# A change to a kernel

A Trainium2 kernel in Tile. Each change is traced through the code before it is run; then its result is given, and at the end why.

## The inputs

From the reference program:

~~~python
D_MODEL = 1024
BATCH = 1
SEQ = 1024
DEPTH = 1
PLE_DIM = 256
GLA_HEADS = 4
GLA_DK = D_MODEL // 2 // GLA_HEADS
GLA_DV = D_MODEL // GLA_HEADS
GLA_GATE_RANK = 16
GLA_GATE_TEMP = 16.0
GLA_CHUNK = 64
DSA_HEADS = 16
DSA_HEAD_DIM = D_MODEL // DSA_HEADS
DSA_LATENT = 128
IDX_HEADS = 8
IDX_DIM = 64
TOPK_MAX = 256
Q_BLOCK = 128
D_FF = 2816
CONV_W = 3
LN_EPS = 1e-5
DEEPNORM_ALPHA = (2.0 * DEPTH) ** 0.25
DEEPNORM_BETA = (8.0 * DEPTH) ** -0.25
SPLIT_SIZES = (
    GLA_HEADS * GLA_DK,
    GLA_HEADS * GLA_DK,
    GLA_HEADS * GLA_DV,
    GLA_HEADS * GLA_DV,
    GLA_GATE_RANK,
    DSA_HEADS * DSA_LATENT,
    DSA_LATENT,
    IDX_HEADS * IDX_DIM,
    IDX_DIM,
    IDX_HEADS,
    2 * D_MODEL,
)
IN_COLS = sum(SPLIT_SIZES)
kernel_name = 'hybrid_gla_dsa_convffn_block'
_first_inputs = setup_inputs
_narrow_inputs = setup_inputs
~~~

The reference program's inputs, by name, type and shape:

~~~text
x: float32 [1, 1024, 1024]
p: float32 [1, 1, 1024, 256]
w_in: float32 [1, 1024, 7896]
w_gla_gate_up: float32 [1, 16, 512]
b_gla_gate: float32 [1, 512]
g_gla_norm: float32 [1, 1024]
w_gla_proj: float32 [1, 1024, 1024]
g_ckv_norm: float32 [1, 128]
w_uv: float32 [1, 16, 128, 64]
w_dsa_proj: float32 [1, 1024, 1024]
w_out: float32 [1, 1024, 1024]
ln1_g: float32 [1, 1024]
ln1_b: float32 [1, 1024]
w_up: float32 [1, 1024, 5632]
conv_w: float32 [1, 3, 5632]
conv_b: float32 [1, 5632]
w_down: float32 [1, 2816, 1024]
ln2_g: float32 [1, 1024]
ln2_b: float32 [1, 1024]
w_ple: float32 [1, 256, 1024]
w_ple_gate: float32 [1, 1024, 1024]
ln3_g: float32 [1, 1024]
ln3_b: float32 [1, 1024]
~~~

## The kernel

This version passes the check below. Parts that the changes do not touch are left out, as marked.

~~~python
from contextlib import ExitStack
import concourse.bass as bass
import concourse.tile as tile
from concourse import mybir
from concourse.masks import make_identity
from concourse._compat import with_exitstack
F32 = mybir.dt.float32
F32R = mybir.dt.float32r
F16 = mybir.dt.float16
BF16 = mybir.dt.bfloat16
AF = mybir.ActivationFunctionType
ALU = mybir.AluOpType
PSUM = bass.MemoryType.PSUM
DRAM = bass.MemoryType.DRAM
P = 128
L = 1024
D = 1024
NT = L // P
KT = D // P
HALF = 512
GH, DK, DV, RANK = 4, 128, 256, 16
DH, DC, DHD = 16, 128, 64
IH, ID = 8, 64
TOPK = 256
PLE = 256
FF = 2816
NF = FF // P
EPS = 1e-5
ALPHA = 2.0 ** 0.25
C_GQ, C_GK, C_GV, C_GR, C_GA = 0, 512, 1024, 2048, 3072
C_DQ, C_CKV, C_IQ, C_IK, C_IW, C_GATE = 3088, 5136, 5264, 5776, 5840, 5848
NEG = -3.0e38
TAKEN = -3.4e38
@with_exitstack
def hybrid_block(ctx: ExitStack, tc: tile.TileContext, x, p, w_in, w_gate_up, b_gate, g_gla, w_gla,
# ... lines 36 to 38 left out
    V, S, G, T = nc.vector, nc.scalar, nc.gpsimd, nc.tensor
    tap = tap or (lambda name, ap: None)
    x, p, out = x[0], p[0, 0], out[0]
    def kview(w):
        return w.rearrange("(kt p) c -> p kt c", p=P)
    win_v, wgla_v, wdsa_v, wout_v = (kview(w[0]) for w in (w_in, w_gla, w_dsa, w_out))
    wup_v, wdown_v, wpg_v = (kview(w[0]) for w in (w_up, w_down, w_ple_gate))
    def pool(name, bufs=1, space=bass.MemoryType.SB, stack=ctx, **kw):
        return stack.enter_context(tc.tile_pool(name=name, bufs=bufs, space=space, reuse_waits="tile", **kw))
    cp = pool("const")
    wp = pool("wstream")
    apool = pool("acta", 4)
    dp = ctx.enter_context(tc.tile_pool(name="scratch", bufs=1, space=DRAM))
    PS = {}
    def psum_banks(stack, tag, **kw):
        for name, bufs in kw.items():
            PS[name] = pool(f"ps_{tag}_{name}", bufs, PSUM, stack)
    ident = cp.tile([P, P], F32, name="ident")
    make_identity(nc, ident)
    mhalf = cp.tile([P, 16], F32, name="mhalf")
    G.memset(mhalf, -0.5)
    ones1 = cp.tile([P, 1], F32, name="ones1")
    G.memset(ones1, 1.0)
    early = cp.tile([P, 1], F32, name="early")
    S.activation(early, ones1, AF.Copy)
    uid = [0]
    with tc.tile_pool(name="ps_warm", bufs=1, space=PSUM, reuse_waits="tile") as wps:
        warm = wps.tile([P, P], F32, name="warm")
        for _ in range(16):
            T.transpose(warm, ident, ident)
    def turn_tile(dst, src):
        T.transpose(dst, src, ident)
    def nm(s):
        uid[0] += 1
        return f"{s}_{uid[0]}"
    def bank(kind="mm", shape=(P, HALF)):
        return PS[kind].tile(list(shape), F32, name=nm(kind), tag=kind)
    def hi_of(dst, src, eng, scale=1.0):
        if eng == "A":
            S.activation(dst, src, AF.Copy, scale=scale)
        else:
            (V if eng == "V" else G).tensor_scalar(dst, src, scale, 0.0, ALU.mult, ALU.add)
    def lo_of(dst, src, hi, eng):
        (G if eng == "G" else V).tensor_tensor(out=dst, in0=src, in1=hi.bitcast(F32), op=ALU.subtract)
    def split(hi, lo, src, eh="A", el="V"):
        hi_of(hi, src, eh)
        lo_of(lo, src, hi, el)
    WX = {"more": None, "n": 0}
    def wparts():
        if WX["more"] is None:
            return wp, 4
        WX["n"] += 1
        return (wp, 4) if WX["n"] % 6 in (1, 2, 3, 4) else (WX["more"], 2)
    def wload(view, kt0, nkt, cols, eh="A", el="G", after=None):
        n = sum(b - a for a, b in cols)
        per, sub = 1024 // n, 512 // n
        out_ = []
        for k0 in range(0, nkt, per):
            nk = min(per, nkt - k0)
            raw = wp.tile([P, 1024], F32, name=nm("wr"), tag="wr", bufs=2)
            rv = raw[:, :nk * n].rearrange("p (k c) -> p k c", k=nk)
            o = 0
            with ExitStack() if after is None else tc.issue_after(after.ins):
                for a, b in cols:
                    nc.sync.dma_start(rv[:, :, o:o + b - a], view[:, kt0 + k0:kt0 + k0 + nk, a:b])
                    o += b - a
            for s0 in range(0, nk, sub):
                ns = min(sub, nk - s0)
                pl, nb = wparts()
                hi = pl.tile([P, 512], F32R, name=nm("wh"), tag="wh", bufs=nb)
                lo = pl.tile([P, 512], F32R, name=nm("wl"), tag="wl", bufs=nb)
                split(hi[:, :ns * n], lo[:, :ns * n], raw[:, s0 * n:(s0 + ns) * n], eh, el[len(out_) % len(el)])
                out_.append((hi[:, :ns * n].rearrange("p (k c) -> p k c", k=ns),
                             lo[:, :ns * n].rearrange("p (k c) -> p k c", k=ns), k0 + s0))
        return out_
    def each_k(units):
        for wh, wl, k0 in units:
            for k in range(wh.shape[1]):
                yield wh[:, k], wl[:, k], k0 + k
    def big(pl, tag):
        return [(pl.tile([P, KT, HALF], F32R, name=nm(tag + "h"), tag=tag),
                 pl.tile([P, KT, HALF], F32R, name=nm(tag + "l"), tag=tag)) for _ in range(2)]
    def mm(ps, l, r, start, stop):
        T.matmul(ps, lhsT=l, rhs=r, start=start, stop=stop)
    def mm3(ps, l, r, start, stop):
        mm(ps, l[0], r[0], start, False)
        mm(ps, l[0], r[1], False, False)
        mm(ps, l[1], r[0], False, stop)
    def fm_half(units, src, h, ps):
        for wh, wl, k in each_k(units):
            mm3(ps, (wh, wl), (src[h][0][:, k], src[h][1][:, k]), k == 0, k == KT - 1)
    def tok(src, t):
        h, l = src[t // 4]
        s = slice((t % 4) * P, (t % 4 + 1) * P)
        return h[:, :, s], l[:, :, s]
    def tm_tile(units, lhs, ps, nk=KT):
        for wh, wl, k in each_k(units):
            mm3(ps, (lhs[0][:, k], lhs[1][:, k]), (wh, wl), k == 0, k == nk - 1)
    def rsqrt_of(dst, src, scale, eps, n):
        G.tensor_scalar(dst, src, scale, eps, ALU.mult, ALU.add)
        G.tensor_tensor(out=dst, in0=dst, in1=mhalf[:, :n], op=ALU.pow)
    def quad(a):
        return a.rearrange("p (a b) -> p a b", b=P)
    def transpose_in(dst, t, src):
        h, l = tok(dst, t)
        for g in range(2):
            pt = bank("pt", (P, 4, P))
            for k in range(4):
                c = (g * 4 + k) * P
                turn_tile(pt[:, k], src[:, c:c + P])
            split(h[:, g * 4:g * 4 + 4], l[:, g * 4:g * 4 + 4], pt)
    def bcast_row(pl, vec, n, name, **kw):
        t = pl.tile([P, n], F32, name=name, **kw)
        nc.sync.dma_start(t, vec.unsqueeze(0).to_broadcast([P, n]))
        return t
    def merge(*streams):
        order = []
        for i, st in enumerate(streams):
            st, a, b = st if isinstance(st, tuple) else (st, 0.0, 1.0)
            for j, f in enumerate(st):
                order.append((a + (b - a) * (j + 0.5) / len(st), i, j, f))
        for _, _, _, f in sorted(order, key=lambda o: o[:3]):
            f()
    d_tg = [dp.tile([P, L], F32, name=f"d_tg{j}") for j in range(16)]
    d_oa = [dp.tile([P, L], F32, name=f"d_oa{j}") for j in range(8)]
    d_ob = [dp.tile([P, L], F32, name=f"d_ob{j}") for j in range(8)]
    d_ma = [dp.tile([P, L], F32, name=f"d_ma{j}") for j in range(8)]
    def load_fm_steps(dst, pl, tag, src, g):
        def one(k):
            def f():
                if k == 0:
                    dst.append(tuple(pl.tile([P, KT, HALF], F32R, name=nm(tag + x), tag=tag) for x in "hl"))
                raw = wp.tile([P, 1024], F32, name=nm("wr"), tag="wr", bufs=2)
                for i in range(2):
                    nc.sync.dma_start(raw[:, i * HALF:(i + 1) * HALF], src[k + i][:, g * HALF:(g + 1) * HALF])
                rv = raw.rearrange("p (k c) -> p k c", k=2)
                split(dst[-1][0][:, k:k + 2], dst[-1][1][:, k:k + 2], rv, "A", "VG"[k // 2 % 2])
            return f
        return [one(k) for k in range(0, KT, 2)]
    def load_fm(pl, tag, src):
        dst = []
        for g in range(2):
            for f in load_fm_steps(dst, pl, tag, src, g):
                f()
        return dst
    oa = []
    def ya_steps(j, g):
        st = {}
        def part(k0):
            def f():
                if k0 == 0:
                    if True:
                        ya_weights(j)
                    st["ps"] = bank()
                    st["tg"] = YA["pool"].tile([P, L], F32, name=nm("ya"), tag=YA["tag"], bufs=YA["bufs"])[:, :HALF]
                    nc.sync.dma_start(st["tg"], d_tg[j][:, g * HALF:(g + 1) * HALF])
                for wh, wl, k in each_k(YW[j]):
                    if k0 <= k < k0 + 2:
                        mm3(st["ps"], (wh, wl), (oa[g][0][:, k], oa[g][1][:, k]), k == 0, k == KT - 1)
                if k0 == KT - 2:
                    V.scalar_tensor_tensor(st["tg"], st["tg"], 1.0, st["ps"], ALU.add, ALU.mult)
                    nc.sync.dma_start(d_ma[j][:, g * HALF:(g + 1) * HALF], st["tg"])
            return f
        return [part(k0) for k0 in range(0, KT, 2)]
    YW, YA = {}, {}
    def ya_weights(j):
        if j not in YW:
            YW[j] = wload(wgla_v, 0, KT, [(j * P, (j + 1) * P)], "A", "G")
    ya_order = [(0, 0), (1, 0), (2, 0), (0, 1), (1, 1), (2, 1)] + [(j, g) for j in range(3, 8) for g in range(2)]
    yas = ExitStack()
    xT = big(apool, "A")
    with ExitStack() as mix:
        mp = pool("mix", stack=mix)
        cTh = mp.tile([P, L], F32R, name="cTh")
        cTl = mp.tile([P, L], F32R, name="cTl")
        sp = mix.enter_context(ExitStack())
        scp = pool("score", stack=sp)
        score = [scp.tile([P, (t + 1) * P], F32, name=f"score{t}") for t in range(NT)]
        seg1 = mix.enter_context(ExitStack())
        psum_banks(seg1, "a", mm=4, pt=2, sm=2)
        WX["more"] = pool("wmore", stack=seg1)
        LATE_GATES = 4
        gatep = pool("gates", 2, stack=seg1)
        gaS = gatep.tile([64 + RANK, L], F32R, name="gaS", bufs=1)
        wgS = gatep.tile([64 + RANK, GH * DK], F32R, name="wgS", bufs=1)
        reset = gatep.tile([P, HALF // 2], F32, name="reset", bufs=1)
        G.memset(reset, 1.0)
        G.memset(reset.rearrange("p (c k) -> p c k", k=64)[:, :, 0:1], 0.0)
        for q in (gaS, wgS):
            for c in range(0, q.shape[1], 256):
                hi_of(q[:, c:c + 256], reset[:64 + RANK], "G", 0.0)
        HI1, LO, HI2 = (slice(r, r + RANK) for r in (0, 32, 64))
        def gate_half(j, g, w, place):
            st = {}
            def part(k0):
                def f():
                    if k0 == 0:
                        w[j] = w.get(j) or wload(win_v, 0, KT, [(C_GATE + j * P, C_GATE + (j + 1) * P)], "G", "G")
                        st["ps"] = bank()
                    for wh, wl, k in each_k(w[j]):
                        if k0 <= k < k0 + 2:
                            mm3(st["ps"], (wh, wl), (xT[g][0][:, k], xT[g][1][:, k]), k == 0, k == KT - 1)
                    if k0 == KT - 2:
                        tg = place()
                        S.activation(tg, st["ps"], AF.Tanh, scale=0.5)
                        nc.sync.dma_start(d_tg[j][:, g * HALF:(g + 1) * HALF], tg)
                return f
            return [part(k0) for k0 in range(0, KT, 2)]
        def gates(lo, hi, halves=(0, 1)):
            w = {}
            return [f for j in range(lo, hi) for g in halves
                    for f in gate_half(j, g, w, lambda: gatep.tile([P, HALF], F32, name=nm("tg"), tag="tg"))]
        def run(steps):
            for f in steps:
                f()
        with ExitStack() as c1:
            ip = pool("idx", stack=c1)
            xp = pool("xin", 3, stack=c1)
            misc_cols = [(C_CKV, C_CKV + DC), (C_GA, C_GA + RANK), (C_IW, C_IW + IH), (C_IK, C_IK + ID)]
            NM = DC + RANK + IH + ID
            ms = ip.tile([P, NT, NM + ID], F32, name="ms")
            ssq = ip.tile([P, NT], F32, name="ssq")
            sqj = ip.tile([P, DC], F32, name="sqj")
            mu = None
            for t in range(NT):
                xt = xp.tile([P, D], F32, name=nm("xt"), tag="xt", bufs=2)
                for c in ((0, HALF), (HALF, D)) if t == 0 else ((0, D),):
                    nc.sync.dma_start(xt[:, c[0]:c[1]], x[t * P:(t + 1) * P, c[0]:c[1]])
                transpose_in(xT, t, xt)
                if mu is None:
                    mu = wload(win_v, 0, KT, misc_cols, "A", "V")
            for t in range(NT):
                ps = bank("sm")
# ... lines 272 to 276 left out
            iw = ip.tile([P, NT, IH], F32, name="iw")
            V.tensor_scalar(iw, ms[:, :, DC + RANK:DC + RANK + IH], IH ** -0.5 * ID ** -0.5, 0.0,
                            ALU.mult, ALU.add)
            rms = ip.tile([P, NT], F32, name="rms")
            rsqrt_of(rms, ssq, 1.0 / DC, EPS, NT)
            ikh = ip.tile([P, L], F32R, name="ikh")
            ikl = ip.tile([P, L], F32R, name="ikl")
            for g in range(2):
                s = slice(g * HALF, (g + 1) * HALF)
                pt = bank("pt", (P, 4, P))
                for k in range(4):
                    turn_tile(pt[:, k], ms[:, g * 4 + k, NM - ID:])
                split(quad(ikh[:, s]), quad(ikl[:, s]), pt)
            iqs = ip.tile([P, IH, L], F32R, name="iqs")
            for j in range(4):
                un = wload(win_v, 0, KT, [(C_IQ + j * P, C_IQ + (j + 1) * P)], "A", "G")
                for g in range(2):
                    s = slice(g * HALF, (g + 1) * HALF)
# ... lines 295 to 299 left out
                    hi = xp.tile([P, HALF], F32R, name=nm("xh"), tag="xh", bufs=2)
                    S.activation(hi[ID:], ps[ID:], AF.Copy)
                    V.tensor_copy(iqs[:ID, 2 * j + 1, s], hi[ID:].bitcast(F32))
                    V.tensor_tensor(out=iqs[ID:, 2 * j + 1, s], in0=ps[ID:], in1=hi[ID:].bitcast(F32),
                                    op=ALU.subtract)
            for t in range(NT):
                V.scalar_tensor_tensor(ms[:, t, :DC], ms[:, t, :DC], rms[:, t:t + 1], gck, ALU.mult, ALU.mult)
            for g in range(2):
                s = slice(g * HALF, (g + 1) * HALF)
                pt = bank("pt", (P, 4, P))
                for k in range(4):
                    turn_tile(pt[:, k], ms[:, g * 4 + k, :DC])
                split(quad(cTh[:, s]), quad(cTl[:, s]), pt)
                pt = bank("pt", (P, 4, P))
                for k in range(4):
# ... lines 315 to 319 left out
            def score_step(t, h):
                W = (t + 1) * P
# ... lines 322 to 324 left out
                def f():
                    q = iqs[:, h, t * P:(t + 1) * P]
                    for c in range(nch):
                        s = slice(c * cw, (c + 1) * cw)
                        ps = bank("sm" if (t + h) % 2 else "pt")
                        mm(ps[:, :cw], q, ikh[:, s], True, False)
                        mm(ps[:, :cw], q[:ID], ikl[:ID, s], False, True)
                        rl = xp.tile([P, HALF], F32, name=nm("rl"), tag="rl")
                        S.activation(rl[:, :cw], ps[:, :cw], AF.Relu)
                        if h == 0:
                            V.tensor_scalar(sc[:, s], rl[:, :cw], iw[:, t, h:h + 1], 0.0, ALU.mult, ALU.add)
                        else:
                            V.scalar_tensor_tensor(sc[:, s], rl[:, :cw], iw[:, t, h:h + 1], sc[:, s],
                                                   ALU.mult, ALU.add)
                    if h == IH - 1:
                        G.affine_select(sc[:, t * P:], sc[:, t * P:], pattern=[[-1, P]], compare_op=ALU.is_ge,
                                        fill=NEG, base=0, channel_multiplier=1)
                        tap(f"score{t}", sc)
                return f
            raw = wp.tile([P, 1024], F32, name=nm("wr"), tag="wr", bufs=2)
            for r in (HI1, LO, HI2):
                nc.sync.dma_start(raw[r, :GH * DK], w_gate_up[0])
                hi_of(wgS[r], raw[r, :GH * DK], "A")
            lo_of(wgS[HI2], raw[HI2, :GH * DK], wgS[HI2], "G")
            bg = gatep.tile([P, GH], F32, name="bg", bufs=1)
            nc.sync.dma_start(bg, b_gate[0].rearrange("(h p) -> p h", p=P))
            merge([score_step(t, h) for t in range(NT - 1, 1, -1) for h in range(IH)], gates(0, 8))
            for t in range(2):
                G.memset(score[t], 0.0)
                G.affine_select(score[t][:, t * P:], score[t][:, t * P:], pattern=[[-1, P]],
                                compare_op=ALU.is_ge, fill=NEG, base=0, channel_multiplier=1)
        with ExitStack() as c2:
            hp = pool("gla", stack=c2)
            at = [hp.tile([P, 4, P], F32, name=f"at{i}") for i in range(2)]
# ... lines 359 to 361 left out
            def c64(a):
                return a.rearrange("p (c k) -> p c k", k=64)
            def tck(a):
                return a.rearrange("p (t c k) -> p t c k", c=2, k=64)
            def decay(h):
                z = hp.tile([P, L], F32, name=nm("z"), tag="z")
                b = hp.tile([P, L], F32, name=nm("b"), tag="b")
                for g in range(2):
                    s = slice(g * HALF, (g + 1) * HALF)
                    ps = bank()
                    mm(ps, wgS[:, h * DK:(h + 1) * DK], gaS[:, s], True, True)
                    S.activation(z[:, s], ps, AF.Identity, bias=bg[:, h:h + 1])
                V.scalar_tensor_tensor(b, z, -1.0, z, ALU.mult, ALU.min)
                S.activation(b, b, AF.Exp)
                S.activation(b, b, AF.Ln, bias=ones1)
                V.scalar_tensor_tensor(z, z, 0.0, b, ALU.min, ALU.subtract)
                for g in range(4):
                    s = slice(g * HALF // 2, (g + 1) * HALF // 2)
                    V.tensor_tensor_scan(b[:, s], reset, z[:, s], 0.0, ALU.mult, ALU.add)
                tap(f"bcum{h}", b)
                dec = hp.tile([P, NT, 2], F32, name=nm("dec"), tag="dec", bufs=2)
                S.activation(dec, tck(b)[:, :, :, 63], AF.Exp, scale=I16)
                dec2 = hp.tile([P, NT], F32, name=nm("dec2"), tag="dec2", bufs=2)
                V.tensor_tensor(out=dec2, in0=dec[:, :, 0], in1=dec[:, :, 1], op=ALU.mult)
                e1 = hp.tile([P, L], F32, name=nm("E"), tag="E", bufs=2)
                S.activation(e1, b, AF.Exp, scale=I16)
                e2 = hp.tile([P, L], F32, name=nm("E"), tag="E", bufs=2)
                S.activation(e2, b, AF.Exp, scale=-I16)
                G.tensor_tensor(out=c64(z), in0=c64(b)[:, :, 63:64].to_broadcast([P, 16, 64]), in1=c64(b),
                                op=ALU.subtract)
                S.activation(b, z, AF.Exp, scale=I16)
                return dec, dec2, e1, e2, b
            def project(h, dec, e1, e2, e3):
                qx, kx, v, sg = [], [], [], []
                uq = wload(win_v, 0, KT, [(C_GQ + h * DK, C_GQ + (h + 1) * DK)], "G", "G")
                for g in range(2):
                    s = slice(g * HALF, (g + 1) * HALF)
                    ps = bank()
                    fm_half(uq, xT, g, ps)
                    q = hp.tile([P, 4, 3, 64], F32, name=nm("qx"), tag="qx", bufs=3)
# ... lines 402 to 404 left out
                    G.tensor_tensor(out=q[:, :, 1], in0=q[:, :, 2],
                                    in1=dec[:, g * 4:g * 4 + 4, 0:1].to_broadcast([P, 4, 64]), op=ALU.mult)
                    qx.append(q)
                uk = wload(win_v, 0, KT, [(C_GK + h * DK, C_GK + (h + 1) * DK)], "G", "G")
                for g in range(2):
                    s = slice(g * HALF, (g + 1) * HALF)
                    ps = bank()
                    fm_half(uk, xT, g, ps)
                    k = hp.tile([P, 4, 5, 64], F32, name=nm("kx"), tag="kx", bufs=3)
# ... lines 414 to 417 left out
                    G.tensor_tensor(out=k[:, :, 3], in0=k[:, :, 1],
                                    in1=dec[:, g * 4:g * 4 + 4, 1:2].to_broadcast([P, 4, 64]), op=ALU.mult)
                    kx.append(k)
                un = wload(win_v, 0, KT, [(C_GV + h * DV, C_GV + (h + 1) * DV)], "G", "G")
                for g in range(2):
                    vt = hp.tile([P, 4, DV], F32, name=nm("v"), tag="v", bufs=3)
                    for i2 in range(2):
# ... lines 425 to 427 left out
                        S.activation(vt[:, i2 * 2:i2 * 2 + 2], ps, AF.Copy)
                    v.append(vt)
                gg = hp.tile([P, DV], F32, name=nm("gg"), tag="gg")
                nc.sync.dma_start(gg, g_gla[0, h * DV:(h + 1) * DV].unsqueeze(0).to_broadcast([P, DV]))
                G.tensor_scalar(gg, gg, 0.5, 0.0, ALU.mult, ALU.add)
                un = wload(win_v, 0, KT, [(C_GR + h * DV, C_GR + (h + 1) * DV)], "G", "G")
                for g in range(2):
                    st = hp.tile([P, 4, DV], F32, name=nm("sg"), tag="sg", bufs=2)
                    for i2 in range(2):
                        ps = bank(shape=(P, 2, DV))
                        for i in range(2):
                            tm_tile(un, tok(xT, g * 4 + i2 * 2 + i), ps[:, i])
                        sl = st[:, i2 * 2:i2 * 2 + 2]
                        S.activation(sl, ps, AF.Tanh, scale=0.5)
                        V.scalar_tensor_tensor(sl, sl, 1.0, ps, ALU.add, ALU.mult)
                        G.tensor_tensor(out=sl, in0=sl, in1=gg.unsqueeze(1).to_broadcast([P, 2, DV]), op=ALU.mult)
                    sg.append(st)
                return qx, kx, v, sg
            def flat(a):
                return a.rearrange("p a b -> p (a b)")
            def core(h, dec2, qx, kx, v, sg):
                ssq = hp.tile([P, NT], F32, name=nm("gssq"), tag="gssq", bufs=2)
                rst = hp.tile([P, NT], F32, name=nm("grst"), tag="grst", bufs=2)
                prev = None
                for g in range(2):
                    pa = bank("sm", (P, 4, P))
                    for i in range(4):
                        mm(pa[:64, i, :64], kx[g][:, i, 0], qx[g][:, i, 0], True, True)
                        mm(pa[:, i, 64:], flat(kx[g][:, i, 1:3]), qx[g][:, i, 2], True, True)
                    a = at[g]
                    V.tensor_copy(a[:64, :, :64], pa[:64, :, :64])
                    S.activation(a[:, :, 64:], pa[:, :, 64:], AF.Copy)
                    G.affine_select(a[:64, :, :64], a[:64, :, :64], pattern=[[0, 4], [1, 64]],
                                    compare_op=ALU.is_ge, fill=0.0, base=0, channel_multiplier=-1)
                    G.affine_select(a[:, :, 64:], a[:, :, 64:], pattern=[[0, 4], [1, 64]],
                                    compare_op=ALU.is_ge, fill=0.0, base=64, channel_multiplier=-1)
                    pk = bank("pt", (P, 4, P))
                    for i in range(4):
                        turn_tile(pk[:, i], flat(kx[g][:, i, 3:5]))
                    kt = hp.tile([P, 4, P], F32, name=nm("kt"), tag="kt", bufs=1)
                    S.activation(kt, pk, AF.Copy)
                    for i2 in range(2):
                        po = bank("sm", (P, 2, DV))
                        for i in range(2):
                            t = g * 4 + i2 * 2 + i
                            ti = i2 * 2 + i
                            mm(po[:, i], a[:, ti], v[g][:, ti], True, prev is None)
                            if prev is not None:
                                mm(po[:, i], flat(qx[g][:, ti, 0:2]), prev, False, True)
                            if t < NT - 1:
                                pv = bank("pt")
                                mm(pv[:, :DV], kt[:, ti], v[g][:, ti], True, True)
                                st = hp.tile([P, DV], F32, name=nm("st"), tag="st", bufs=2)
                                if prev is None:
                                    V.tensor_copy(st, pv[:, :DV])
                                else:
                                    V.scalar_tensor_tensor(st, prev, dec2[:, t:t + 1], pv[:, :DV],
                                                           ALU.mult, ALU.add)
                                prev = st
                        t0 = g * 4 + i2 * 2
                        of = hp.tile([P, 2, DV], F32, name=nm("of"), tag="of", bufs=2)
                        for i in range(2):
                            S.activation(of[:, i], po[:, i], AF.Square, accum_out=ssq[:, t0 + i:t0 + i + 1])
                        rsqrt_of(rst[:, t0:t0 + 2], ssq[:, t0:t0 + 2], 1.0 / DV, EPS, 2)
                        for i in range(2):
                            V.scalar_tensor_tensor(of[:, i], po[:, i], rst[:, t0 + i:t0 + i + 1],
                                                   sg[g][:, i2 * 2 + i], ALU.mult, ALU.mult)
                        pt = bank("pt", (P, 2, 2, P))
                        for i in range(2):
                            for vh in range(2):
                                turn_tile(pt[:, vh, i], of[:, i, vh * P:(vh + 1) * P])
                        oT = of
                        S.activation(oT.rearrange("p a (b c) -> p a b c", b=2), pt, AF.Copy)
                        for vh in range(2):
                            nc.sync.dma_start(d_oa[h * 2 + vh][:, t0 * P:(t0 + 2) * P], oT[:, vh])
            dec, dec2, e1, e2, e3 = decay(0)
            run(gates(8, 12))
            for h in range(GH):
                pr = project(h, dec, e1, e2, e3)
                d2 = dec2
                if h + 1 < GH:
                    dec, dec2, e1, e2, e3 = decay(h + 1)
                core(h, d2, *pr)
            run(gates(12, 16 - LATE_GATES) + gates(16 - LATE_GATES, 16, (0,)))
        kp = pool("mask", stack=mix, side="right")
        mask = [kp.tile([P, (t + 1) * P], BF16, name=f"mask{t}") for t in range(NT)]
        for t in range(2):
            V.tensor_copy(mask[t], score[t])
        for pair in ((7, 6), (5, 4), (3, 2)):
            for r in range(TOPK // 8):
                for i, t in enumerate(pair):
                    m8 = mp.tile([P, 8], F32, name=nm("m8"), tag=f"m8_{i}", bufs=1)
                    V.max(m8, score[t])
                    V.match_replace(score[t], m8, score[t], TAKEN)
        for t in range(2, NT):
            V.tensor_scalar(mask[t], score[t], TAKEN, NEG, ALU.not_equal, ALU.mult)
# ... lines 524 to 527 left out
        with ExitStack() as c3:
            psum_banks(c3, "b", mm=6, av=2)
            tp = pool("dsa", stack=c3)
            YA.update(pool=tp, tag="pb", bufs=3)
            SC = DC ** -0.5
            PSC = 2.0 ** 15
            U, Q, QW, O, PB, AV = {}, {}, {}, {}, {}, {}
            turned = [None]
            def up_weights(j):
                def f():
                    raw, uvh, uvl = (tp.tile([P, 4 * DHD], F32R if i else F32, name=nm("uv"), tag=f"uv{i}")
                                     for i in range(3))
                    nc.sync.dma_start(raw.rearrange("p (h d) -> p h d", h=4),
                                      w_uv[0, 4 * j:4 * j + 4].rearrange("h c d -> c h d"))
                    split(uvh, uvl, raw, "G", "G")
                    U[j] = [uvh, uvl]
                return f
            def up_value_steps(j):
                def one(s2):
                    def f():
                        ps = bank(shape=(P, 2, 256))
                        for i in range(2):
                            s = slice((s2 * 2 + i) * P, (s2 * 2 + i + 1) * P)
                            mm3(ps[:, i], (cTh[:, s], cTl[:, s]), U[j][:2], True, True)
                        pv = ps.rearrange("p a (h d) -> p (a h) d", h=4)
                        ut = tp.tile([P, 2, 4, 2, DHD], F32R, name=nm("u"), tag="u", bufs=5)
                        U[j].append(ut)
                        u = ut.rearrange("p a h x d -> p (a h) x d")
                        split(u[:, :, 0], u[:, :, 1], pv)
                    return f
                return [one(s2) for s2 in range(4)]
            def proj_weights(h):
                def f():
                    QW[h] = wload(win_v, 0, KT, [(C_DQ + h * DC, C_DQ + (h + 1) * DC)], "G", "G", turned[0])
                return f
            def proj_steps(h, g):
                st = {}
                def part(k0):
                    def f():
                        if k0 == 0:
                            Q[h, g] = tuple(tp.tile([P, HALF], F32R, name=nm("q"), tag=f"q{i}", bufs=2)
                                            for i in range(2))
                            st["ps"] = bank()
                        for wh, wl, k in each_k(QW[h]):
                            if k0 <= k < k0 + 2:
                                mm3(st["ps"], (wh, wl), (xT[g][0][:, k], xT[g][1][:, k]), k == 0, k == KT - 1)
                        if k0 == KT - 2:
                            split(*Q[h, g], st["ps"])
                    return f
                return [part(k) for k in range(0, KT, 2)]
            def logit_steps(h, r):
                def one(i):
                    def f():
                        if i == 0:
                            PB[h, r] = tp.tile([P, 2 * r + 2, 2, 2, P], F16, name=nm("pt"), tag=f"pt{r}")
                        t, g = 2 * r + i, r // 2
                        W = (t + 1) * P
                        nch = 1 if W <= HALF else 2
                        cw = W // nch
                        qs = slice((t - g * 4) * P, (t - g * 4 + 1) * P)
                        pb = tp.tile([P, L], F32, name=nm("pb"), tag="pb", bufs=3)
                        mx = tp.tile([P, 4], F32, name=nm("mx"), tag="mx", bufs=6)
                        for c in range(nch):
                            s = slice(c * cw, (c + 1) * cw)
                            ps = bank()
                            mm3(ps[:, :cw], (Q[h, g][0][:, qs], Q[h, g][1][:, qs]), (cTh[:, s], cTl[:, s]), True, True)
                            V.tensor_tensor_reduce(out=pb[:, s], in0=ps[:, :cw], in1=mask[t][:, s], scale=-SC,
                                                   scalar=-NEG if c == 0 else mx[:, c - 1:c],
                                                   op0=ALU.add, op1=ALU.min, accum_out=mx[:, c:c + 1])
                        S.activation(pb[:, :W], pb[:, :W], AF.Exp, bias=mx[:, nch - 1:nch], scale=-1.0,
                                     accum_out=mx[:, 3:4])
                        V.tensor_scalar(mx[:, 3:4], mx[:, 3:4], 1.0 / PSC, 0.0, ALU.mult, ALU.add)
                        V.reciprocal(mx[:, 3:4], mx[:, 3:4])
                        ab = tp.tile([P, NT, 2, P], F16, name=nm("ab"), tag="ab", bufs=4)
                        S.activation(ab[:, :t + 1, 0], quad(pb[:, :W]), AF.Copy, scale=mx[:, 3:4])
                        V.scalar_tensor_tensor(ab[:, :t + 1, 1], quad(pb[:, :W]), mx[:, 3:4], ab[:, :t + 1, 0],
                                               ALU.mult, ALU.subtract)
                        turned[0] = nc.sync.dma_start(PB[h, r][:, :t + 1, :, i].rearrange("p s x q -> p (s x) q"),
                                                      ab[:, :t + 1].rearrange("p s x k -> p (s x k)"), transpose=True)
                    return f
                return [one(i) for i in range(2)]
            CV = ["G", "VG", "GVG", "VGGG"]
            def value_steps(h, r):
                pieces = {}
                def conv(p):
                    def f():
                        src = PB[h, r]
                        tt = pieces[p] = tp.tile([P, 2, 2, 2, P], F32R, name=nm("tt"), tag="tt", bufs=3)
                        e = CV[r][p]
                        if p < r:
                            hi_of(tt, src[:, 2 * p:2 * p + 2], e)
                        else:
                            hi_of(tt[:, 0], src[:, 2 * p], e)
                            hi_of(tt[:, 1, :, 1], src[:, 2 * p + 1, :, 1], e)
                    return f
                def add(p):
                    def f():
                        if p == 0 and r % 2 == 0:
                            AV[h, r // 2] = bank("av", (P, 4, P))
                        tt = pieces.pop(p)
                        u = U[h // 4][2 + p]
                        for j in range(2):
                            i0 = 1 if p == r and j == 1 else 0
                            av = AV[h, r // 2][:, 2 * (r % 2) + i0:2 * (r % 2) + 2]
                            uj = u[:, j, h % 4].rearrange("p x d -> p (x d)")
                            first, last = p == 0 and j == 0, p == r and j == 1
                            if not first:
                                mm(av[:DHD], uj[:, :DHD], tt[:, j, 1, i0:], False, False)
                            mm(av, uj, tt[:, j, 0, i0:], first, last)
                            if first:
                                mm(av[:DHD], uj[:, :DHD], tt[:, j, 1, i0:], False, False)
                    return f
                def done():
                    rows = slice(DHD * (h % 2), DHD * (h % 2) + DHD)
                    g = r // 2
                    flat_o = tp.tile([P, HALF], F32, name=nm("obs"), tag="obs", bufs=2)[rows]
                    o = quad(flat_o)
                    av = AV.pop((h, g))
                    S.activation(o, av[DHD:], AF.Copy, scale=1.0 / PSC)
                    V.scalar_tensor_tensor(o, av[:DHD], 1.0 / PSC, o, ALU.mult, ALU.add)
                    O[h, g] = flat_o
                steps = []
                for p in range(r + 2):
                    if p <= r:
                        steps.append(conv(p))
                    if p >= 1:
                        steps.append(add(p - 1))
                return steps + [done] * (r % 2)
            def out_step(h, g):
                def f():
                    rows = slice(DHD * (h % 2), DHD * (h % 2) + DHD)
                    with tc.issue_after(turned[0].ins):
                        nc.sync.dma_start(d_ob[h // 2][rows, g * HALF:(g + 1) * HALF], O.pop((h, g)))
                return f
            LA, LB, VA, VB, LAG, PE_, WL, OL = 0.0, 1.0, 0.0, 1.0, 2, 1.8, 5.9, 2.0
            plan = []
            for j in range(4):
                plan.append(([up_weights(j)], 16 * j - 2.0, 16 * j - 2.0))
                plan.append((up_value_steps(j), 16 * j - 1.9 * (j == 0) + 0.7 * (j > 0), 16 * j + 0.0 * (j == 0) + 3.0 * (j > 0)))
            for h in range(DH):
                plan.append(([proj_weights(h)], 4 * h - WL, 4 * h - WL))
                for g in range(2):
                    plan.append((proj_steps(h, g), 4 * h - 2 + 2 * g, 4 * h - 2 + 2 * g + PE_))
                for r in range(4):
                    i = 4 * h + r
                    plan.append((logit_steps(h, r), i + LA, i + LB))
                    plan.append((value_steps(h, r), i + LAG + VA, i + LAG + VB))
                    if r % 2:
                        plan.append(([out_step(h, r // 2)], i + LAG + OL, i + LAG + OL))
            plan.append((load_fm_steps(oa, apool, "A", d_oa, 0), 60.0, 65.0))
            for n in range(LATE_GATES):
                j, w = 16 - LATE_GATES + n, {}
                steps = gate_half(j, 1, w, lambda: tp.tile([P, L], F32, name=nm("tg"), tag="pb", bufs=3)[:, :HALF])
                plan.append((steps, 62 + n, 63 + n))
            merge(*plan)
    WX.update(more=pool("wmore"), n=0)
    bpool = pool("actb", 4)
    seg3 = ExitStack()
    psum_banks(seg3, "c", mm=6, pt=2)
    YA.update(pool=pool("ya", stack=yas), tag="ya", bufs=2)
    for j in range(2):
        ya_weights(j)
    for f in load_fm_steps(oa, apool, "A", d_oa, 1):
        f()
    for jg in ya_order:
        for f in ya_steps(*jg):
            f()
    yas.close()
    with ExitStack() as c1:
        gp = pool("mixg", 2, stack=c1)
        ob = load_fm(bpool, "B", d_ob)
        mT = big(apool, "A")
        for j in range(8):
            tg = gp.tile([P, L], F32, name=nm("tg"), tag="tg")
            nc.sync.dma_start(tg, d_tg[8 + j])
            ma = gp.tile([P, L], F32, name=nm("ma"), tag="ma")
            nc.sync.dma_start(ma, d_ma[j])
            un = wload(wdsa_v, 0, KT, [(j * P, (j + 1) * P)])
            for g in range(2):
                s = slice(g * HALF, (g + 1) * HALF)
                ps = bank()
                fm_half(un, ob, g, ps)
                V.scalar_tensor_tensor(tg[:, s], tg[:, s], 1.0, ps, ALU.add, ALU.mult)
                V.tensor_tensor(out=ma[:, s], in0=ma[:, s], in1=tg[:, s], op=ALU.add)
                hi_of(mT[g][0][:, j], ma[:, s], "A", 0.5)
                V.scalar_tensor_tensor(mT[g][1][:, j], ma[:, s], 0.5, mT[g][0][:, j].bitcast(F32),
                                       ALU.mult, ALU.subtract)
    rp = pool("resid")
    res = rp.tile([P, NT, D], F32, name="res")
    stats = rp.tile([P, NT, 4, 6], F32, name="stats")
    for t in range(NT):
        nc.sync.dma_start(res[:, t], x[t * P:(t + 1) * P, :])
    def load_gb(pl, g, b):
        return [bcast_row(pl, vec[0], D, nm("gb")) for vec in (g, b)]
    def layer_norm(t, nseg, gb, eps, spread=False, cuts=1):
        r = res[:, t]
        mv = rp.tile([P, 4], F32, name=nm("lnmv"), tag="lnmv", bufs=4)
# ... lines 725 to 737 left out
    def tm_phase(groups, weights, matmuls, combine, finish, extra=None):
        late = []
        for gi, (toks, n, per) in enumerate(groups):
            nseg = 1024 // n
            for cb in range(nseg):
# ... lines 743 to 752 left out
                while late:
                    finish(*late.pop(0))
            late = [(t, nseg) for t in toks]
            if extra is not None:
                extra[gi]()
        while late:
            finish(*late.pop(0))
    FOURS = [(range(4), 256, 2), (range(4, 8), 256, 1)]
    x1T = big(bpool, "B")
    with ExitStack() as c1:
        lp = pool("ln1", stack=c1)
        gb1 = load_gb(lp, ln1_g, ln1_b)
        def fin1(t, nseg):
            layer_norm(t, nseg, gb1, EPS, t in (1, 3, 4, 5))
            tap(f"x1_{t}", res[:, t])
            transpose_in(x1T, t, res[:, t])
        tm_phase(FOURS, lambda c, *e: wload(wout_v, 0, KT, [c], *e),
                 lambda un, t, ps: tm_tile(un, tok(mT, t), ps),
                 lambda ps, rv, *_: V.scalar_tensor_tensor(rv, rv, ALPHA, ps, ALU.mult, ALU.add), fin1)
    seg3.close()
    sizes = [4, 4, 4, 4, 4, 2]
    chunks = [(sum(sizes[:i]), sum(sizes[:i + 1])) for i in range(len(sizes))]
    def down_tile(act, un, t, ps, nk):
        s = slice(t * P, (t + 1) * P)
        for wh, wl, k in each_k(un):
            mm3(ps, (act[0][:, k, s], act[1][:, k, s]), (wh, wl), k == 0, k == nk - 1)
    def add_down(ci, rv, ps):
        if ci == 0:
            V.scalar_tensor_tensor(rv, rv, ALPHA, ps, ALU.mult, ALU.add)
        else:
            V.tensor_tensor(out=rv, in0=rv, in1=ps, op=ALU.add)
    with ExitStack() as c1:
        psum_banks(c1, "d", up=2, mm=2, pt=2)
        fp = pool("ffwork", stack=c1)
        cw = fp.tile([P, 3, 2 * NF], F32, name="cw")
        cbias = fp.tile([P, 2 * NF], F32, name="cbias")
        for i in range(3):
            nc.sync.dma_start(cw[:, i], conv_w[0, i].rearrange("(f p) -> p f", p=P))
        nc.sync.dma_start(cbias, conv_b[0].rearrange("(f p) -> p f", p=P))
        def conv(f, halves=False):
            un = wload(wup_v, 0, KT, [(f * P, (f + 1) * P)])
            if halves:
                ps = [bank() for _ in range(2)]
            else:
# ... lines 797 to 800 left out
            c = fp.tile([P, L], F32, name=nm("cv"), tag="cv", bufs=3)
            def taps(a, b, pss, p0):
                S.activation(c[:, a:b], pss[:, a - p0:b - p0], AF.Identity, bias=cbias[:, f:f + 1],
                             scale=cw[:, 2, f:f + 1])
                for d in (1, 2):
                    a0 = max(a, p0 + d)
                    V.scalar_tensor_tensor(c[:, a0:b], pss[:, a0 - d - p0:b - d - p0], cw[:, 2 - d, f:f + 1],
                                           c[:, a0:b], ALU.mult, ALU.add)
            if halves:
                for g in range(2):
                    taps(g * HALF, (g + 1) * HALF, ps[g], g * HALF)
# ... lines 812 to 817 left out
        def down_block(ci, act, cb):
            f0, f1 = chunks[ci]
            cols = (cb * HALF, cb * HALF + HALF)
            un = wload(wdown_v, f0, f1 - f0, [cols])
            for t in range(NT):
                ps = bank()
                down_tile(act, un, t, ps, f1 - f0)
                add_down(ci, res[:, t, cols[0]:cols[1]], ps)
        prev = None
        for ci, (f0, f1) in enumerate(chunks):
            if f1 - f0 == 4:
                act = tuple(apool.tile([P, 4, L], F32R, name=nm("act"), tag="A") for _ in range(2))
            else:
                pair = apool.tile([P, 2, 2, L], F32R, name=nm("act"), tag="A")
# ... lines 832 to 848 left out
    with ExitStack() as c1:
        lp = pool("ln2", stack=c1)
        gb2 = load_gb(lp, ln2_g, ln2_b)
        PL = {}
        def ple_prep():
            pT = PL["p"] = apool.tile([P, 2, 2, L], F32R, name="pT", tag="A")
            for g in range(2):
                raw = lp.tile([P, 1024], F32, name=nm("pr"), tag="pr")
                pin = raw.rearrange("p (t c) -> p t c", t=4)
                nc.sync.dma_start(pin, p[g * HALF:(g + 1) * HALF].rearrange("(t p) c -> p t c", p=P))
                for k in range(2):
                    pt = bank("pt", (P, 4, P))
                    for i in range(4):
                        turn_tile(pt[:, i], pin[:, i, k * P:(k + 1) * P])
                    s = slice(g * HALF, (g + 1) * HALF)
                    split(quad(pT[:, 0, k, s]), quad(pT[:, 1, k, s]), pt)
        def ple_weights():
            wpl = PL["w"] = apool.tile([P, 2, 2, D], F32R, name="wpl", tag="A")
            for k in range(2):
                raw = (lp if k == 0 else wp).tile([P, 1024], F32, name=nm("wr"), tag="wr" if k else "pr", bufs=1 + k)
                nc.sync.dma_start(raw, w_ple[0, k * P:(k + 1) * P, :])
                split(wpl[:, 0, k], wpl[:, 1, k], raw, "A", "VG"[k])
        def fin2(t, nseg):
            layer_norm(t, nseg, gb2, EPS, t % 2 == 1)
            tap(f"x2_{t}", res[:, t])
            transpose_in(x2T, t, res[:, t])
        def last_down(un, t, ps):
            c = slice(t * P, (t + 1) * P)
            for wh, wl, k in each_k(un):
                a = last2[k // 4]
                mm3(ps, (a[0][:, k % 4, c], a[1][:, k % 4, c]), (wh, wl), k == 0, k == f1 - f0 - 1)
        tm_phase(FOURS, lambda c, *e: wload(wdown_v, f0, f1 - f0, [c], *e), last_down,
                 lambda ps, rv, *_: add_down(1, rv, ps), fin2, (ple_prep, ple_weights))
    with ExitStack() as c1:
        lp = pool("ln3", stack=c1)
        gb3 = load_gb(lp, ln3_g, ln3_b)
        thb = apool.tile([P, 8, HALF], F32, name="thb", tag="A")
        pT, wpl = PL["p"], PL["w"]
        slot = [0]
        def ple_combine(ps, rv, t, per, cols):
            n = cols[1] - cols[0]
            pw = bank(shape=(P, per, n))
# ... lines 891 to 900 left out
        def fin3(t, nseg):
            for a, b in layer_norm(t, nseg, gb3, 4.0 * EPS, cuts=1 + (t == NT - 1)):
                nc.sync.dma_start(out[t * P:(t + 1) * P, a:b], res[:, t, a:b])
# ... lines 904 to 906 left out
_INS = ['x', 'p', 'w_in', 'w_gla_gate_up', 'b_gla_gate', 'g_gla_norm', 'w_gla_proj', 'g_ckv_norm', 'w_uv',
        'w_dsa_proj', 'w_out', 'ln1_g', 'ln1_b', 'w_up', 'conv_w', 'conv_b', 'w_down', 'ln2_g', 'ln2_b',
        'w_ple', 'w_ple_gate', 'ln3_g', 'ln3_b']
_OUTS = [((1, 1024, 1024), 'float32')]
def kernel(**inputs):
# ... lines 912 to 918 left out
    for name in _INS:
        a = _np.ascontiguousarray(inputs[name])
        arrays[f"in_{name}_dram"] = a
        args.append(nc.dram_tensor(f"in_{name}_dram", a.shape, _mybir.dt.from_np(a.dtype), kind="ExternalInput").ap())
    for i, (shape, dtype) in enumerate(_OUTS):
        dt = _mybir.dt.from_np(_np.dtype(dtype))
        args.append(nc.dram_tensor(f"out_{i}_dram", shape, dt, kind="ExternalOutput").ap())
# ... lines 926 to 931 left out
~~~

## The check

Each version is built for the chip and then run in the instruction-level simulator with its race detector on. The run must end, and the outputs must be finite and agree with the reference within bounds. A version can fail by a data race, a semaphore race, a deadlock, NaN or inf, wrong values, a read of memory that it has not written, or a refusal by the build. The simulator fills memory that was never written with NaN and refuses most reads of bytes that still belong to an earlier tile. Tile gives a tile its slot at its first write; tiles of one tag take their slots in the order in which the code first writes them, while other ready work may be reordered; a deadlock over slots is found when the kernel is built.

## Change 1, to the kernel above

~~~diff
--- before.py
+++ after.py
@@ -163,24 +163,17 @@
     d_oa = [dp.tile([P, L], F32, name=f"d_oa{j}") for j in range(8)]
     d_ob = [dp.tile([P, L], F32, name=f"d_ob{j}") for j in range(8)]
     d_ma = [dp.tile([P, L], F32, name=f"d_ma{j}") for j in range(8)]
-    def load_fm_steps(dst, pl, tag, src, g):
-        def one(k):
-            def f():
-                if k == 0:
-                    dst.append(tuple(pl.tile([P, KT, HALF], F32R, name=nm(tag + x), tag=tag) for x in "hl"))
-                raw = wp.tile([P, 1024], F32, name=nm("wr"), tag="wr", bufs=2)
-                for i in range(2):
-                    nc.sync.dma_start(raw[:, i * HALF:(i + 1) * HALF], src[k + i][:, g * HALF:(g + 1) * HALF])
-                rv = raw.rearrange("p (k c) -> p k c", k=2)
-                split(dst[-1][0][:, k:k + 2], dst[-1][1][:, k:k + 2], rv, "A", "VG"[k // 2 % 2])
-            return f
-        return [one(k) for k in range(0, KT, 2)]
+    def load_fm_half(pl, tag, src, g):
+        dst = tuple(pl.tile([P, KT, HALF], F32R, name=nm(tag + x), tag=tag) for x in "hl")
+        for k in range(0, KT, 2):
+            raw = wp.tile([P, 1024], F32, name=nm("wr"), tag="wr", bufs=2)
+            for i in range(2):
+                nc.sync.dma_start(raw[:, i * HALF:(i + 1) * HALF], src[k + i][:, g * HALF:(g + 1) * HALF])
+            rv = raw.rearrange("p (k c) -> p k c", k=2)
+            split(dst[0][:, k:k + 2], dst[1][:, k:k + 2], rv, "A", "VG"[k // 2 % 2])
+        return dst
     def load_fm(pl, tag, src):
-        dst = []
-        for g in range(2):
-            for f in load_fm_steps(dst, pl, tag, src, g):
-                f()
-        return dst
+        return [load_fm_half(pl, tag, src, g) for g in range(2)]
     oa = []
     def ya_steps(j, g):
         st = {}
@@ -204,7 +197,7 @@
     def ya_weights(j):
         if j not in YW:
             YW[j] = wload(wgla_v, 0, KT, [(j * P, (j + 1) * P)], "A", "G")
-    ya_order = [(0, 0), (1, 0), (2, 0), (0, 1), (1, 1), (2, 1)] + [(j, g) for j in range(3, 8) for g in range(2)]
+    ya_order = [(0, 0), (1, 0), (0, 1), (1, 1)] + [(j, g) for j in range(2, 8) for g in range(2)]
     yas = ExitStack()
     xT = big(apool, "A")
     with ExitStack() as mix:
@@ -217,7 +210,6 @@
         seg1 = mix.enter_context(ExitStack())
         psum_banks(seg1, "a", mm=4, pt=2, sm=2)
         WX["more"] = pool("wmore", stack=seg1)
-        LATE_GATES = 4
         gatep = pool("gates", 2, stack=seg1)
         gaS = gatep.tile([64 + RANK, L], F32R, name="gaS", bufs=1)
         wgS = gatep.tile([64 + RANK, GH * DK], F32R, name="wgS", bufs=1)
@@ -228,26 +220,25 @@
             for c in range(0, q.shape[1], 256):
                 hi_of(q[:, c:c + 256], reset[:64 + RANK], "G", 0.0)
         HI1, LO, HI2 = (slice(r, r + RANK) for r in (0, 32, 64))
-        def gate_half(j, g, w, place):
+        def gate_steps(j):
             st = {}
-            def part(k0):
+            def part(g, k0):
                 def f():
+                    if g == 0 and k0 == 0:
+                        st["w"] = wload(win_v, 0, KT, [(C_GATE + j * P, C_GATE + (j + 1) * P)], "G", "G")
                     if k0 == 0:
-                        w[j] = w.get(j) or wload(win_v, 0, KT, [(C_GATE + j * P, C_GATE + (j + 1) * P)], "G", "G")
                         st["ps"] = bank()
-                    for wh, wl, k in each_k(w[j]):
-                        if k0 <= k < k0 + 2:
+                    for wh, wl, k in each_k(st["w"]):
+                        if k0 <= k < k0 + 4:
                             mm3(st["ps"], (wh, wl), (xT[g][0][:, k], xT[g][1][:, k]), k == 0, k == KT - 1)
-                    if k0 == KT - 2:
-                        tg = place()
+                    if k0 == 4:
+                        tg = gatep.tile([P, HALF], F32, name=nm("tg"), tag="tg")
                         S.activation(tg, st["ps"], AF.Tanh, scale=0.5)
                         nc.sync.dma_start(d_tg[j][:, g * HALF:(g + 1) * HALF], tg)
                 return f
-            return [part(k0) for k0 in range(0, KT, 2)]
-        def gates(lo, hi, halves=(0, 1)):
-            w = {}
-            return [f for j in range(lo, hi) for g in halves
-                    for f in gate_half(j, g, w, lambda: gatep.tile([P, HALF], F32, name=nm("tg"), tag="tg"))]
+            return [part(g, k0) for g in range(2) for k0 in (0, 4)]
+        def gates(lo, hi):
+            return [f for j in range(lo, hi) for f in gate_steps(j)]
         def run(steps):
             for f in steps:
                 f()
@@ -508,7 +499,7 @@
                 if h + 1 < GH:
                     dec, dec2, e1, e2, e3 = decay(h + 1)
                 core(h, d2, *pr)
-            run(gates(12, 16 - LATE_GATES) + gates(16 - LATE_GATES, 16, (0,)))
+            run(gates(12, 16))
         kp = pool("mask", stack=mix, side="right")
         mask = [kp.tile([P, (t + 1) * P], BF16, name=f"mask{t}") for t in range(NT)]
         for t in range(2):
@@ -659,7 +650,9 @@
                     with tc.issue_after(turned[0].ins):
                         nc.sync.dma_start(d_ob[h // 2][rows, g * HALF:(g + 1) * HALF], O.pop((h, g)))
                 return f
-            LA, LB, VA, VB, LAG, PE_, WL, OL = 0.0, 1.0, 0.0, 1.0, 2, 1.8, 5.9, 2.0
+            def oa_steps(g):
+                return [lambda: oa.append(load_fm_half(apool, "A", d_oa, g))]
+            LA, LB, VA, VB, LAG, PE_, WL, OL = 0.0, 1.0, 0.0, 1.0, 2.3, 1.8, 5.9, 2.0
             plan = []
             for j in range(4):
                 plan.append(([up_weights(j)], 16 * j - 2.0, 16 * j - 2.0))
@@ -674,21 +667,16 @@
                     plan.append((value_steps(h, r), i + LAG + VA, i + LAG + VB))
                     if r % 2:
                         plan.append(([out_step(h, r // 2)], i + LAG + OL, i + LAG + OL))
-            plan.append((load_fm_steps(oa, apool, "A", d_oa, 0), 60.0, 65.0))
-            for n in range(LATE_GATES):
-                j, w = 16 - LATE_GATES + n, {}
-                steps = gate_half(j, 1, w, lambda: tp.tile([P, L], F32, name=nm("tg"), tag="pb", bufs=3)[:, :HALF])
-                plan.append((steps, 62 + n, 63 + n))
+            for g in range(2):
+                plan.append((oa_steps(g), 60.2 + 1.8 * g, 60.2 + 1.8 * g))
+            for n in range(4):
+                plan.append((ya_steps(*ya_order.pop(0)), 62 + n, 63 + n))
             merge(*plan)
     WX.update(more=pool("wmore"), n=0)
     bpool = pool("actb", 4)
     seg3 = ExitStack()
     psum_banks(seg3, "c", mm=6, pt=2)
     YA.update(pool=pool("ya", stack=yas), tag="ya", bufs=2)
-    for j in range(2):
-        ya_weights(j)
-    for f in load_fm_steps(oa, apool, "A", d_oa, 1):
-        f()
     for jg in ya_order:
         for f in ya_steps(*jg):
             f()
~~~

### Trace

1. Hunks in order.
   - `load_fm_steps` becomes `load_fm_half`: same tiles (`tag`, two `[P, KT, HALF]` F32R) and same `wr` raws, done in one call.
   - `ya_order` starts (0,0),(1,0),(0,1),(1,1).
   - `LATE_GATES` is gone.
   - `gate_half` becomes `gate_steps(j)`: four parts per j instead of eight; `mm` banks, `gatep` tag `tg`.
   - `run(gates(12, 16))` in c2.
   - `oa_steps(g)` is added and LAG goes from 2 to 2.3, shifting `value_steps` and `out_step`.
   - The plan now has oa loads at 60.2 and 62.0 (tag "A") and four `ya_steps` at 62..66 (`pb`, `mm`, `wh`/`wl`), and loses the late gates.
   - After c3, the explicit `ya_weights` and the oa load of half 1 are gone.

2. `load_fm_half`. For k = 0, 2, 4, 6 it fills raw columns 0:512 and 512:1024 from `src[k]` and `src[k+1]`, then splits into `dst[0][:, k:k+2]` and `dst[1][:, k:k+2]`. All eight k are written. `load_fm` returns a list of two pairs, the shape `ob[h][0][:, k]` needs. Closed.

3. `gate_steps`. Trips are (g=0,k0=0), (0,4), (1,0), (1,4). The first loads `st["w"]` and takes a bank, doing k=0..3 with start at k=0. The second does k=4..7 with stop at 7, then Tanh into a `tg` and a DMA to `d_tg[j][:, 0:512]`. The third takes a new bank into `st["ps"]`; the weights are still in `st["w"]`. Each j has its own `st`. In the merge with the score steps (`sm` and `pt` banks), one gate bank is open at a time out of mm=4. Weights: n=128, per=8, sub=4, so two hi/lo units per j, as before.

4. Are all `d_tg` halves written? gates(0,8), gates(8,12) and gates(12,16) cover 16 tensors, both halves. The mix phase reads `d_tg[8 + j]` in full and ya reads j = 0..7. The removed g=1 gates in c3 leave no unwritten column. Closed by `run(gates(12, 16))`.

5. Slots of tag "A". `apool` has 4 slots, all taken by `xT`. oa half 0 (60.2) needs the two slots of `xT[0]`. Their last reader is `proj_steps(15, 0)`, from 58 over 1.8, last part at 58 + 1.8*3.5/4 = 59.575. That comes before 60.2. oa half 1 (62.0) needs the slots of `xT[1]`; the last reader is `proj_steps(15, 1)`, last part at 60 + 1.575 = 61.575, before 62.0. The g=1 gates, which would have read `xT[1]` until 66, are gone from the plan. Closed. The lambda in `oa_steps(g)` binds the function's own g, so halves 0 and 1 are loaded and appended in that order.

6. Does each ya step find its data? `ya_steps(0,0)` first runs at 62.125 with `oa[0]` appended at 60.2. `(1,0)` starts at 63.125. `(0,1)` starts at 64.125 and needs `oa[1]`, appended at 62.0. `(1,1)` starts at 65.125. `d_oa` is written by `core` in c2, before. `d_tg[0]` and `d_tg[1]` come from c1. `YA["pool"]` is `tp` while the merge runs. The popped four plus (2..7, both g) make all 16 halves of `d_ma`, which the mix phase reads in full.

7. Weights of ya. `ya_weights(0)` takes 2 `wh` and 2 `wl`, and `ya_weights(1)` two more of each. `wp` alone gives 4 (the lines that reset `WX["more"]` after c2 are left out; `proj_weights` calls the same `wload` in c3). Both j=0 and j=1 stay live until 66. Is there another `wload` in between? The last `proj_weights(15)` is at 60 - 5.9 = 54.1, with its last reader at 61.575. So QW[15] holds two, j=0 takes the two of QW[14] (done by 57.575), and j=1 takes those of QW[15]. The count is exactly 4 and nothing later in c3 asks for more. After c3, j=2 takes over slots whose readers are all earlier. Closed.

8. `pb` has 3 slots. The ya tile is first written at 62.125 and last read after 62.875. Logit steps at 62.25 and 62.75 take one `pb` each, and each finishes inside its own step. That is three tiles in total, and the next ya tile at 63.125 follows the release of the first. n=1 repeats this with r=3. At 64 and later there are no logits. The `mm` banks: ya holds one while two logit steps of two banks each pass, so five of 6. The combine `V.scalar_tensor_tensor(st["tg"], ..., st["ps"], ...)` has one PSUM input and writes F32 to SBUF, which the Trainium skill's "PSUM — Partial Sum Buffer" allows.

9. LAG 2.3 and `PB`. Tag `pt{r}` has one slot. `PB[h, r]` is written from i+0.25 and read until i+3.3; the next head's write is at i+4.25. Closed. `AV[h, 0]` runs until 4h+1+3.3 = 4h+4.3 and `AV[h, 1]` begins after 4h+4.3, with two `av` banks. Groups sharing a bank stay sequential, so a start of the odd r clears bits only of a finished group. `obs`: done near i+3.24, stored at i+4.3, next done at i+5.24; two slots suffice, and `O.pop` follows its `done`.

10. LAG and tag `u`, 5 slots. Let J be the next group of four heads. Its tiles are first written at 16J + 0.7 + 2.3*(s+0.5)/4 = 0.9875, 1.5625, 2.1375, 2.7125. Old tiles are last read by value_steps of i = 16J-1, now from 16J+1.3, nine steps: add0 at 1.578, add1 at 1.8, add2 at 2.022, add3 at 2.133. The first new tile uses the fifth slot. The second needs old u0, whose last read (1.578) now stands after it in the code (1.5625); with LAG 2 the read was at 1.278. Is this a cycle?

11. Follow that. The blocked instructions are the hi and lo writes of the new u1. add0 needs `tt` from conv0 (at 1.356, earlier), the AV bank of `(h, 1)` (already open), and old u0. None of these depends on the new u1. Its first reader is value_steps(4J, 1), from 3.3. The new u1's `ps` holds one of six mm banks, and only the proj part at 1.575 stands between; it uses a bank it already holds. The first writes of tag `u` stay in order, while the ready matmuls of add0 may be scheduled ahead; they release u0. No edge leads back, so it is a wait and not a cycle. The third needs u1 (read at 1.8 < 2.1375) and the fourth u2 (2.022 < 2.7125). So one out-of-order handover occurs per group, resolved by reordering.

12. Do the new u tiles exist in time? value_steps(4J, 0) starts at 2.3 and reads index 2, appended at 0.9875; p=1 is needed after 3.3, with all four appended by 2.7125. Python indexing holds.

13. Order of first writes after c3: `mT` and `ob` come after the ya loop in code. `YA.update` precedes the loop, whose first item is (2,0) and which loads its own weights inside `part(0)`. The removed `ya_weights` loop was only an early load. No pool grows.

14. Weighing. Data, slots and halves are all covered. The riskiest new access is the write of the second new `u` tile at 16J+1.5625, ahead of the last read of old u0. It is closed by add0 depending only on `hi_of(tt[...])` and older tiles, so it can run first. The next riskiest, oa half 1 over `xT[1]`, closes on 61.575 < 62.0. The forecast is a pass, with the residual risk a slot deadlock at `u`.

Verdict before the run: it passes the check (chance of passing: 82 in 100).

### Result

The version passed the check.

## Why change 1 passed

A near version deadlocked:

~~~text
DeadlockException: Deadlock detected!
Tile wh_2079_10990 (needed by I-10992, InstActivation from kernel.py::78) is waiting for a slot of tag 'wh' of pool 'wstream' (bufs=4); all of that tag's slots are held by wh_2053_10826, wh_2055_10830, wh_2061_10856, wh_2063_10860.
Tile ya_2088_11057 (needed by I-11058, InstDMACopy from kernel.py::194) is waiting for a slot of tag 'ya' of pool 'ya' (bufs=2); all of that tag's slots are held by ya_2084_10999, ya_2086_11028.
Tile wr_2100_11182 (needed by I-11183, InstDMACopy from kernel.py::103) is waiting for a slot of tag 'wr' of pool 'wstream' (bufs=2); all of that tag's slots are held by wr_2078_10988, wr_2091_11114.
[cut]
~~~

From that version to this one (the hunks that bear on the fault; 5 others are left out):

~~~diff
--- before.py
+++ after.py
@@ -205,5 +198,5 @@
         if j not in YW:
             YW[j] = wload(wgla_v, 0, KT, [(j * P, (j + 1) * P)], "A", "G")
-    ya_order = [(0, 0), (1, 0), (2, 0), (0, 1), (1, 1), (2, 1)] + [(j, g) for j in range(3, 8) for g in range(2)]
+    ya_order = [(0, 0), (1, 0), (0, 1), (1, 1)] + [(j, g) for j in range(2, 8) for g in range(2)]
     yas = ExitStack()
     xT = big(apool, "A")
@@ -675,12 +668,8 @@
                     if r % 2:
                         plan.append(([out_step(h, r // 2)], i + LAG + OL, i + LAG + OL))
-            plan.append((load_fm_steps(oa, apool, "A", d_oa, 0), 60.0, 65.0))
-            for n in range(LATE_GATES):
-                j, w = 16 - LATE_GATES + n, {}
-                steps = gate_half(j, 1, w, lambda: tp.tile([P, L], F32, name=nm("tg"), tag="pb", bufs=3)[:, :HALF])
-                plan.append((steps, 62 + 4.0 * n / LATE_GATES, 62 + 4.0 * (n + 1) / LATE_GATES))
-            for j in range(2):
-                plan.append(([lambda j=j: ya_weights(j)], 65.0 + j / 2, 65.0 + j / 2))
-            plan.append((load_fm_steps(oa, apool, "A", d_oa, 1), 66.0, 66.5))
+            for g in range(2):
+                plan.append((oa_steps(g), 60.2 + 1.8 * g, 60.2 + 1.8 * g))
+            for n in range(4):
+                plan.append((ya_steps(*ya_order.pop(0)), 62 + n, 63 + n))
             merge(*plan)
     WX.update(more=pool("wmore"), n=0)
~~~

The likeliest place to break was tag `wh` of `wp`, four slots, two per `ya_weights(j)`. Here `ya_order` opens `(0, 0), (1, 0), (0, 1), (1, 1)`, and `ya_steps(*ya_order.pop(0))` puts exactly these four in the merge. Every reader of weights 0 and 1 therefore precedes the first write of weights 2.

The near version loaded weights 0 and 1 inside c3, where the message shows all four `wh` slots of `wstream` taken, then ran `WX.update(more=pool("wmore"), n=0)`. Weights 2 so counted n = 1, 2 and went to `wp` again, while (2, 0) stood before (0, 1) and (1, 1). Counting `nm` names, `wh_2079` is the first unit of weights 2, the holders are weights 0 and 1, and `ya_2084`, `ya_2086`, `ya_2088` are (2, 0), (0, 1), (1, 1). The slots wait for readers written behind the waiter. Why (0, 1) could not slip ahead is not named by the message.

The starting kernel keeps the order (2, 0) before (0, 1), but calls `ya_weights` after the reset: weights 0 and 1 take n = 1..4, weights 2 take n = 5, 6 and land in `WX["more"]`. The rule comes from code and message: four slots, `% 6 in (1, 2, 3, 4)`.

On a chip. No chip run of this version is shown, and a pass in the simulator leaves that open.

The trace in hindsight. Step 7 decided it: the slot count is "exactly 4", and j=2 takes slots "whose readers are all earlier". Step 7 also says "Both j=0 and j=1 stay live until 66"; the last parts of (0, 1) and (1, 1) stand at 64.875 and 65.875, which does not move the conclusion.

Step 11 rests on a guess about the scheduler: "may be scheduled ahead". The order it found is real, 1.5625 before 1.578, and the pass shows that this handover of `u` does not deadlock when built. The near version shows that reordering does not rescue every such inversion. Step 7 leaned on left-out lines for `WX["more"]` in c3; the near message supports `wstream`. The other recounted merge positions hold.

To carry over. When weight loads move across a reset of a counter that chooses their pool, recount which pool each load gets, and check that the last readers of the held slots precede the next load in code.
